# A change to a kernel

A Trainium2 kernel in Tile. Each change is traced through the code before it is run; then its result is given, and at the end why.

## The inputs

From the reference program:

~~~python
D_MODEL = 1024
BATCH = 1
SEQ = 1024
DEPTH = 2
GRID_W = 64
CTX_LEN = 256
N_MIXERS = 2
RET_HEADS = 4
RET_QK_DIM = D_MODEL // RET_HEADS
RET_V_DIM = 2 * D_MODEL // RET_HEADS
RET_CHUNK = 128
DECAY_EXP_FWD = 5.0
DECAY_EXP_BWD = 5.5
ROPE_BASE = 10000.0
CONV_WIDTH = 3
FFN_HIDDEN = -(-8 * D_MODEL // (3 * 256)) * 256
N_RET_LAYERS = (DEPTH + N_MIXERS - 1) // N_MIXERS
N_CONV_LAYERS = DEPTH // N_MIXERS
EPS = 1e-6
kernel_name = "hybrid_retention_shortconv_dit"
_drawn_inputs = setup_inputs
def setup_inputs(seed: int = 0) -> dict:
    key = jax.random.key(seed)
    ks = jax.random.split(key, 20)
    D, F = D_MODEL, FFN_HIDDEN
    nrm = jax.random.normal
    f32 = jnp.float32
    return {
        "x": nrm(ks[0], (BATCH, SEQ, D), f32),
        "c": nrm(ks[1], (BATCH, D), f32),
        "ctx": nrm(ks[2], (BATCH, CTX_LEN, D), f32),
        "c_ctx": nrm(ks[3], (D,), f32),
        "ada_w": nrm(ks[4], (DEPTH, D, 6 * D), f32) * (0.5 * D ** -0.5),
        "ada_b": nrm(ks[5], (DEPTH, 6 * D), f32) * 0.02,
        "norm_mix": 1.0 + 0.02 * nrm(ks[6], (DEPTH, D), f32),
        "norm_ffn": 1.0 + 0.02 * nrm(ks[7], (DEPTH, D), f32),
        "ret_w_qkvg": nrm(ks[8], (N_RET_LAYERS, D, 6 * D), f32) * D ** -0.5,
        "ret_w_o": nrm(ks[9], (N_RET_LAYERS, 2 * D, D), f32) * (2 * D) ** -0.5,
        "conv_w_in": nrm(ks[10], (N_CONV_LAYERS, D, 3 * D), f32) * D ** -0.5,
        "conv_w": nrm(ks[11], (N_CONV_LAYERS, CONV_WIDTH, D), f32) * CONV_WIDTH ** -0.5,
        "conv_w_out": nrm(ks[12], (N_CONV_LAYERS, D, D), f32) * D ** -0.5,
        "ffn_w1": nrm(ks[13], (DEPTH, D, F), f32) * D ** -0.5,
        "ffn_w3": nrm(ks[14], (DEPTH, D, F), f32) * D ** -0.5,
        "ffn_w2": nrm(ks[15], (DEPTH, F, D), f32) * F ** -0.5,
        "final_norm": 1.0 + 0.02 * nrm(ks[16], (D,), f32),
    }
def setup_inputs(seed=0):
    import zlib
    import numpy as np
    out = dict(_drawn_inputs(seed))
    spreads = {}
    factors = {'norm_mix': 3.885, 'norm_ffn': 6.457, 'final_norm': 2.85}
    for name, (base, spread) in spreads.items():
        noise = np.random.default_rng([zlib.crc32(name.encode()), seed]).standard_normal(out[name].shape)
        drawn = base * np.exp(spread * noise) if base else spread * noise
        out[name] = __import__('jax').numpy.asarray(drawn.astype(out[name].dtype))
    for name, factor in factors.items():
        out[name] = (out[name] * factor).astype(out[name].dtype)
    return out
~~~

## The kernel

This version passes the check below.

~~~python
from collections import deque
from contextlib import ExitStack
import numpy as np
import concourse.bass as bass
import concourse.tile as tile
from concourse import mybir
from concourse._compat import with_exitstack
from concourse.masks import make_identity
F32 = mybir.dt.float32
F32R = mybir.dt.float32r
I32 = mybir.dt.int32
AF = mybir.ActivationFunctionType
ALU = mybir.AluOpType
P = 128
D = 1024
T = 1024
CTX = 256
TB = 512
NTB = T // TB
KT = D // P
HEADS = 4
DK = 256
DV = 512
NCH = T // P
NCX = CTX // P
FH = 2816
FT = FH // P
EPS = 1e-6
R_O = ((0, 6), (6, 6), (12, 4))
R_F = ((0, 6), (6, 6), (12, 6), (18, 4))
R_C = ((0, 4), (4, 4))
C_ADAB = 0
C_NMIX = 96
C_NFFN = 112
C_FIN = 128
C_CONV = 136
N_COLS = 160
N_UNITS = 38
N_EXTRA = 6
N_TILES = 13
W_AHEAD = 8
E_GROUP = 3
@with_exitstack
def hybrid_kernel(ctx: ExitStack, tc: tile.TileContext, a: dict):
    nc = tc.nc
    const = ctx.enter_context(tc.tile_pool(name="const", bufs=1))
    up = ctx.enter_context(tc.tile_pool(name="up", bufs=N_UNITS))
    tp = ctx.enter_context(tc.tile_pool(name="tp", bufs=N_TILES))
    sm = ctx.enter_context(tc.tile_pool(name="sm", bufs=4))
    dr = ctx.enter_context(tc.tile_pool(name="dr", bufs=1, space=bass.MemoryType.DRAM))
    pp = ctx.enter_context(
        tc.tile_pool(name="pp", bufs=8, space=bass.MemoryType.PSUM, reuse_waits="tile")
    )
    def unit():
        return up.tile([P, 2, 512], F32R, tag="u", name="u")
    def raw():
        return up.tile([P, 1024], F32, tag="u", name="raw")
    def ttile():
        return tp.tile([P, 512], F32, tag="t", name="tt")
    first_phase = ExitStack()
    extra = {"e": first_phase.enter_context(tc.tile_pool(name="ep", bufs=N_EXTRA))}
    def raw2():
        return extra["e"].tile([P, 1024], F32, tag="e", name="raw2")
    def next_phase():
        first_phase.close()
        extra["l"] = ctx.enter_context(tc.tile_pool(name="lp", bufs=2 * N_EXTRA))
    def ttile2():
        return extra["l"].tile([P, 512], F32, tag="l", name="t2")
    def bank():
        return pp.tile([P, 512], F32, tag="p", name="ps")
    cols = const.tile([P, N_COLS], F32, name="cols")
    nc.sync.dma_start(cols, a["cols"])
    cc = const.tile([P, KT, 2], F32, name="cc")
    nc.sync.dma_start(cc, a["cc"])
    sc = const.tile([P, KT, 2], F32, name="sc")
    nc.scalar.activation(sc, cc, AF.Silu)
    ident = const.tile([P, P], F32, name="ident")
    make_identity(nc, ident)
    ones = const.tile([P, P], F32, name="ones")
    nc.vector.memset(ones, 1.0)
    hooks = deque()
    def nothing():
        pass
    def unit_done(n=1):
        for _ in range(n):
            if hooks:
                work = hooks.popleft()
                work()
                if work is nothing:
                    return
    def flush():
        while hooks:
            hooks.popleft()()
    def split(dst_hi, dst_lo, src, eng=None):
        nc.scalar.copy(dst_hi, src)
        (eng or nc.vector).tensor_sub(dst_lo, src, dst_hi.bitcast(F32))
    def mm3(ps, w_hi, w_lo, x_hi, x_lo, first, last, group=True):
        kw = {} if group else {"skip_group_check": True}
        nc.tensor.matmul(ps, w_hi, x_lo, start=first, stop=False, **kw)
        nc.tensor.matmul(ps, w_lo, x_hi, start=False, stop=False, **kw)
        nc.tensor.matmul(ps, w_hi, x_hi, start=False, stop=last, **kw)
    def rsqrt(dst, v, n):
        s = sm.tile([P, 8], I32, tag="rs_i", name="rs_i")
        nc.vector.tensor_scalar(
            s[:, :n], v.bitcast(I32), 1, None, op0=ALU.logical_shift_right
        )
        nc.vector.tensor_scalar(
            dst.bitcast(I32), s[:, :n], -1, 1597463007, op0=ALU.mult, op1=ALU.add
        )
        for _ in range(3):
            u = sm.tile([P, 8], F32, tag="rs_u", name="rs_u")
            nc.vector.tensor_tensor(u[:, :n], dst, dst, op=ALU.mult)
            nc.vector.scalar_tensor_tensor(
                u[:, :n], u[:, :n], -0.5, v, op0=ALU.mult, op1=ALU.mult
            )
            nc.vector.scalar_tensor_tensor(
                dst, u[:, :n], 1.5, dst, op0=ALU.add, op1=ALU.mult
            )
    def to_scale(s, gain):
        nc.vector.scalar_tensor_tensor(s, s, 1.0, gain, op0=ALU.add, op1=ALU.mult)
    def ada_raw(i, b):
        out = []
        for half in range(2):
            r = raw()
            nc.sync.dma_start(r, a["ada_w"][i, b, :, half * 1024 : (half + 1) * 1024])
            out += [r[:, k * 256 : (k + 1) * 256] for k in range(4)]
        return out
    mods = {
        (i, n): const.tile([P, KT], F32, name=f"ada_{i}_{n}")
        for i, n in ((0, 2), (0, 4), (0, 3), (0, 5), (1, 1), (1, 0), (1, 2), (1, 4), (1, 3), (1, 5))
    }
    gains = {(0, 4): C_NFFN, (1, 1): C_NMIX + 8, (1, 4): C_NFFN + 8}
    todo = deque((i, n, b) for i, n in mods for b in range(4))
    def ada_next():
        if not todo:
            return
        i, n, b = todo.popleft()
        r = ada_raw(i, n * 4 + b)
        box = []
        def rows(k0, k1):
            if k0 == 0:
                box.append(ttile()[:, :256])
                nc.vector.tensor_scalar(box[0], r[0], sc[:, 0, 0:1], None, op0=ALU.mult)
            for kt in range(max(k0, 1), k1):
                nc.vector.scalar_tensor_tensor(
                    box[0], r[kt], sc[:, kt, 0:1], box[0], op0=ALU.mult, op1=ALU.add
                )
        def over_partitions():
            ps = bank()
            for j in range(2):
                nc.tensor.matmul(
                    ps[:, j : j + 1], box[0][:, j * P : (j + 1) * P], ones[:, 0:1],
                    start=True, stop=True,
                )
            o = C_ADAB + i * 48 + n * 8 + b * 2
            out = mods[i, n][:, b * 2 : b * 2 + 2]
            nc.vector.tensor_tensor(out, ps[:, :2], cols[:, o : o + 2], op=ALU.add)
            if (i, n) in gains:
                to_scale(out, cols[:, gains[i, n] + b * 2 : gains[i, n] + b * 2 + 2])
        hooks.extend(lambda k=k: rows(k, k + 2) for k in range(0, KT, 2))
        hooks.extend([nothing, over_partitions])
    def until(ready):
        while not ready():
            hooks.popleft()()
    def urgent(work):
        hooks.extendleft(reversed(work))
    def ada_both(i, chunk, mid=nothing):
        cps = bank()
        for half in range(2):
            ps = bank()
            for e in range(2):
                r = ada_raw(i, chunk * 4 + half * 2 + e)
                for kt in range(KT):
                    nc.tensor.matmul(
                        ps[:2, e * 256 : (e + 1) * 256], sc[:, kt], r[kt],
                        start=kt == 0, stop=kt == KT - 1,
                    )
            row = ttile()
            nc.scalar.copy(row[:2], ps[:2])
            if half == 0:
                mid()
            for n in range(4):
                c = half * 4 + n
                nc.tensor.transpose(
                    cps[:, 2 * c : 2 * c + 2], row[:2, n * P : (n + 1) * P], ident[:2, :2]
                )
        out = const.tile([P, KT, 2], F32, name=f"adab_{i}_{chunk}")
        o = C_ADAB + i * 48 + chunk * 8
        nc.vector.tensor_tensor(
            out, cps[:, : 2 * KT].rearrange("p (k v) -> p k v", v=2),
            cols[:, o : o + 8].unsqueeze(2).to_broadcast([P, KT, 2]), op=ALU.add,
        )
        return out
    def sq_add(acc, h, first, n=512, eng=nc.vector):
        if first:
            nc.scalar.activation(acc[:, :n], h, AF.Square)
        else:
            s = ttile()
            nc.scalar.activation(s[:, :n], h, AF.Square)
            eng.tensor_tensor(acc[:, :n], acc[:, :n], s[:, :n], op=ALU.add)
    def rstd_diag(acc, n):
        nb = n // P
        ps = bank()
        for j in range(nb):
            nc.tensor.matmul(
                ps[:, j : j + 1], acc[:, j * P : (j + 1) * P], ones[:, 0:1],
                start=True, stop=True,
            )
        v = sm.tile([P, 8], F32, tag="rs_v", name="rs_v")
        nc.vector.tensor_scalar(
            v[:, :nb], ps[:, :nb], 1.0 / D, EPS, op0=ALU.mult, op1=ALU.add
        )
        y = sm.tile([P, 8], F32, tag="rs_y", name="rs_y")
        rsqrt(y[:, :nb], v[:, :nb], nb)
        dg = ttile()
        for j in range(nb):
            nc.vector.tensor_scalar(
                dg[:, j * P : (j + 1) * P], ident, y[:, j : j + 1], None, op0=ALU.mult
            )
        return dg
    def spread(dg, n):
        rb = bank()
        nc.tensor.matmul(rb[:, :n], ones, dg[:, :n], start=True, stop=True)
        return rb
    def modulated(dst_hi, dst_lo, h, s, sh, rb, n, eng=None):
        nc.vector.scalar_tensor_tensor(
            h, h, s, rb[:, :n], op0=ALU.mult, op1=ALU.mult
        )
        if eng is None:
            nc.scalar.activation(dst_hi, h, AF.Identity, bias=sh)
            nc.vector.scalar_tensor_tensor(
                dst_lo, h, sh, dst_hi.bitcast(F32), op0=ALU.add, op1=ALU.subtract
            )
        else:
            nc.scalar.activation(h, h, AF.Identity, bias=sh)
            split(dst_hi, dst_lo, h, eng)
    def load_raw(src, nk, alloc=raw):
        out = []
        for j in range(2):
            r = alloc()
            nc.sync.dma_start(r[:, : nk * P], src[:, j * nk * P : (j + 1) * nk * P])
            out.append(r)
        return out
    def pair_steps(out, src, nk):
        raws = []
        room = [None, 4]
        def part(j, kt, n):
            if room[1] == 4:
                room[:] = unit(), 0
            u, used = room
            s = slice(used * P, (used + n) * P)
            split(u[:, 0, s], u[:, 1, s], raws[j][:, kt * P : (kt + n) * P])
            for k in range(n):
                c = slice((used + k) * P, (used + k + 1) * P)
                out[kt + k, j] = (u[:, 0, c], u[:, 1, c])
            room[1] += n
        steps = [lambda: raws.extend(load_raw(src, nk))]
        used = 4
        for j in range(2):
            kt = 0
            while kt < nk:
                used %= 4
                n = min(4 - used, nk - kt)
                steps.append(lambda j=j, kt=kt, n=n: part(j, kt, n))
                used += n
                kt += n
        return steps
    def load_pair(src, nk):
        out = {}
        for step in pair_steps(out, src, nk):
            step()
        return out
    def grouped(steps, n):
        def run(i):
            for step in steps[i : i + n]:
                step()
        return [lambda i=i: run(i) for i in range(0, len(steps), n)]
    def product(xs, w, nk, tb, j):
        ps = bank()
        for kt in range(nk):
            x = xs[kt, tb]
            mm3(ps, *w[kt, j], x[:, 0], x[:, 1], kt == 0, kt == nk - 1)
        return ps
    def linear(xs, nk, blocks, tokens_first=False, between=None, pops=1):
        def one(w, tb, consume):
            until(lambda: len(w) == 2 * nk and all((kt, tb) in xs for kt in range(nk)))
            for j in range(2):
                consume(j, tb, product(xs, w, nk, tb, j), False)
                unit_done(pops)
        ws = {}
        def weights(n):
            if n < len(blocks) and n not in ws:
                src = blocks[n][0]
                ws[n] = src if isinstance(src, dict) else load_pair(src, nk)
        weights(0)
        if tokens_first:
            for tb in range(NTB):
                for n, (_, consume, *_) in enumerate(blocks):
                    weights(n + 1)
                    one(ws[n], tb, consume)
                if between is not None:
                    between(tb)
        else:
            for n, (_, consume, *_) in enumerate(blocks):
                weights(n + 1)
                for tb in range(NTB):
                    one(ws[n], tb, consume)
    def dram_steps(xs, src, k0, n):
        keys = [(k, tb) for tb in range(NTB) for k in range(n)]
        raws = {}
        def step(i):
            if i < len(keys):
                k, tb = keys[i]
                raws[i] = ttile()
                nc.sync.dma_start(raws[i], src(k0 + k, tb))
            if i >= 2:
                xs[keys[i - 2]] = in_parts(raws.pop(i - 2))
        return [lambda i=i: step(i) for i in range(len(keys) + 2)]
    def from_dram(xs, src, k0, n):
        for step in dram_steps(xs, src, k0, n):
            step()
    def in_parts(src):
        u = unit()
        split(u[:, 0], u[:, 1], src)
        return u
    S_X = {4: "21-11", 5: "22", 2: "11", 3: "12-22", 1: "11+22", 6: "11+12", 7: "21+22"}
    S_W = {4: "22", 5: "11+12", 2: "21+22", 3: "11", 1: "11+22", 6: "21-11", 7: "12-22"}
    S_ORDER = (4, 5, 2, 3, 1, 6, 7)
    S_AHEAD = 4
    def combined(parts, name, eng):
        if len(name) == 2:
            return parts[name]
        t = ttile()
        op = ALU.add if name[2] == "+" else ALU.subtract
        eng.tensor_tensor(t, parts[name[:2]], parts[name[3:]], op=op)
        return t
    def s_operand(xs, b, n, kt):
        name = S_X[n]
        parts = {f"{i + 1}{j + 1}": (kt + 4 * i, j) for i in range(2) for j in range(2)}
        if name in parts and parts[name] in xs:
            return xs[parts[name]]
        t = combined(
            {k: b[v] for k, v in parts.items()}, name, nc.gpsimd if kt % 2 else nc.vector
        )
        u = unit()
        split(u[:, 0], u[:, 1], t)
        return u
    def strassen(xc, blocks, tail, alloc=raw):
        seq = [(p, n) for p in range(len(blocks)) for n in S_ORDER]
        raws, ws = {}, {}
        def load(p):
            if p < len(blocks) and p not in raws:
                r = load_raw(blocks[p][0], KT, alloc)
                raws[p] = {
                    f"{j + 1}{i + 1}": r[j][:, i * 512 : (i + 1) * 512]
                    for i in range(2) for j in range(2)
                }
        def weight(i):
            if i < len(seq):
                p, n = seq[i]
                t = combined(raws[p], S_W[n], nc.vector)
                u = unit()
                split(u[:, 0], u[:, 1], t)
                ws[i] = u
        ahead = [lambda: load(0)] + [lambda i=i: weight(i) for i in range(S_AHEAD)]
        return ahead, lambda: strassen_products(xc, blocks, tail, seq, ws, load, weight)
    def strassen_products(xc, blocks, tail, seq, ws, load, weight):
        banks, m = {}, {}
        for i, (p, n) in enumerate(seq):
            consume = blocks[p][1]
            if n == S_ORDER[0]:
                load(p + 1)
                blocks[p][2]()
            if i == len(seq) - tail[0]:
                tail[1]()
            until(lambda: i in ws and len(xc[n]) == 4)
            weight(i + S_AHEAD)
            first = {4: "v", 5: "z", 1: "x", 6: "y"}.get(n)
            where = first or {2: "v", 3: "z", 7: "x"}[n]
            if first:
                banks[where] = bank()
            ps, w = banks[where], ws.pop(i)
            for kt in range(4):
                c = slice(kt * P, (kt + 1) * P)
                x = xc[n][kt]
                mm3(
                    ps, w[:, 0, c], w[:, 1, c], x[:, 0], x[:, 1],
                    first is not None and kt == 0, kt == 3, False,
                )
            if n in (4, 5, 1):
                m[n] = ttile()
                nc.scalar.copy(m[n], ps)
            if n == 2:
                consume(1, 0, ps, False)
            if n == 3:
                consume(0, 1, ps, False)
                nc.vector.tensor_sub(m[4], m[4], m[5])
                nc.vector.tensor_add(m[5], m[4], ps)
                nc.vector.tensor_sub(m[5], m[5], banks["v"])
            if n == 1:
                nc.vector.tensor_add(m[5], m[5], m[1])
            if n == 6:
                nc.vector.tensor_add(m[5], m[5], ps)
                consume(1, 1, m[5], True)
            if n == 7:
                nc.vector.tensor_add(m[4], m[4], ps)
                consume(0, 0, m[4], True)
            unit_done()
    def spilled(name, *counts, shape=(P, 512)):
        if not counts:
            return dr.tile(list(shape), F32, name=name)
        return [spilled(f"{name}_{i}", *counts[1:], shape=shape) for i in range(counts[0])]
    q_d = spilled("q_d", HEADS, 2, NTB)
    k_d = spilled("k_d", HEADS, (NCH + NCX) // 2)
    v_d = spilled("v_d", HEADS, NCH + NCX)
    g_d = spilled("g_d", HEADS, NCH)
    s_d = spilled("s_d", HEADS, NTB)
    og_d = spilled("og_d", HEADS, NTB, shape=(P, 4, 512))
    u_d = spilled("u_d", FT, NTB)
    h_d = spilled("h_d", KT, NTB)
    def piece(src):
        out = []
        for e in range(2):
            r = raw2()
            nc.sync.dma_start(r, src[:, e * 1024 : (e + 1) * 1024])
            out += [r[:, :512], r[:, 512:]]
        return out
    ct = [ttile() for _ in range(KT // 2)]
    for t, src in zip(ct, a["cxT"]):
        nc.scalar.dma_start(t, src)
    ch = [ct[kt // 2][:, (kt % 2) * CTX : (kt % 2 + 1) * CTX] for kt in range(KT)]
    acc = ttile()
    for kt, h in enumerate(ch):
        sq_add(acc, h, kt == 0, CTX)
    box = {}
    s1 = ada_both(0, 1, lambda: box.update(dg=rstd_diag(acc, CTX)))
    to_scale(s1, cols[:, C_NMIX : C_NMIX + 8].unsqueeze(2).to_broadcast([P, KT, 2]))
    ctx_blocks = [a["w_kc"][0, j] for j in range(2)]
    ctx_blocks += [a["w_v"][h // 2, h % 2] for h in range(HEADS)]
    c_raws, c_ws = {}, {}
    def ctx_load(n):
        if n < 2 * len(ctx_blocks):
            c_raws[n] = piece(ctx_blocks[n // 2][n % 2])
    def ctx_weight(b, kt):
        if b < len(ctx_blocks):
            c_ws[b, kt] = in_parts(c_raws[2 * b + kt // 4][kt % 4])
    def middle():
        rb = spread(box["dg"], CTX)
        for kt, h in enumerate(ch):
            nc.vector.scalar_tensor_tensor(
                h, h, s1[:, kt, 1:2], rb[:, :CTX], op0=ALU.mult, op1=ALU.mult
            )
        ctx_load(0)
        ctx_load(1)
        for kt in range(4):
            ctx_weight(0, kt)
    sh1 = ada_both(0, 0, middle)
    ac = {}
    for kt, h in enumerate(ch):
        if kt % 2 == 0:
            x = unit()
        ac[kt] = x[:, :, (kt % 2) * CTX : (kt % 2 + 1) * CTX]
        sh = sh1[:, kt, 1:2]
        nc.scalar.activation(ac[kt][:, 0], h, AF.Identity, bias=sh)
        nc.vector.scalar_tensor_tensor(
            ac[kt][:, 1], h, sh, ac[kt][:, 0].bitcast(F32), op0=ALU.add, op1=ALU.subtract
        )
    xr = [raw() for _ in range(KT)]
    xt = {(kt, tb): xr[kt][:, tb * TB : (tb + 1) * TB] for kt in range(KT) for tb in range(NTB)}
    xc = {n: {} for n in S_ORDER}
    def load_x(tb):
        for kt in range(KT):
            nc.sync.dma_start(xt[kt, tb], a["xT"][kt, tb])
    def x_hooks(tb):
        box = {}
        def sq(k2):
            if k2 == 0:
                box["acc"] = ttile()
            for kt in (2 * k2, 2 * k2 + 1):
                sq_add(box["acc"], xt[kt, tb], kt == 0, TB, nc.gpsimd)
        def diag():
            box["dg"] = rstd_diag(box["acc"], TB)
        def mod(k2):
            if k2 == 0:
                box["rb"] = spread(box["dg"], TB)
            for kt in (2 * k2, 2 * k2 + 1):
                h = xt[kt, tb]
                nc.vector.scalar_tensor_tensor(
                    h, h, s1[:, kt, 0:1], box["rb"], op0=ALU.mult, op1=ALU.mult
                )
                nc.scalar.activation(h, h, AF.Identity, bias=sh1[:, kt, 0:1])
        return (
            [lambda k2=k2: sq(k2) for k2 in range(4)],
            [nothing, diag, nothing, nothing] + [lambda k2=k2: mod(k2) for k2 in range(4)],
        )
    def x_operand(n, kt):
        xc[n][kt] = s_operand({}, xt, n, kt)
    def operand_hooks(n):
        return [lambda kt=kt: x_operand(n, kt) for kt in range(4)]
    kdec = const.tile([P, HEADS, NCH + NCX, 2], F32, name="kdec")
    nc.scalar.dma_start(kdec, a["kdec"])
    odec = const.tile([P, HEADS, 2], F32, name="odec")
    nc.scalar.dma_start(odec, a["odec"])
    lg = [
        [float(np.float32(np.log1p(-np.exp2(-e - h)))) for e in (5.0, 5.5)]
        for h in range(HEADS)
    ]
    steps = NCX + NCH
    vs, qh, kh, sh, st, s_hl, part, loaded, gates = {}, {}, {}, {}, {}, {}, {}, {}, {}
    ss = [sm.tile([P, NCH], F32, name=f"ss{h}", bufs=1) for h in range(HEADS)]
    ys = [sm.tile([P, NCH], F32, name=f"ys{h}", bufs=1) for h in range(HEADS)]
    def chunk(n, d):
        return NCH + n if n < NCX else (n - NCX if d == 0 else NCH + NCX - 1 - n)
    def get(key, src):
        if key not in loaded:
            t = ttile2() if key[0] == "v" else ttile()
            nc.sync.dma_start(t, src)
            loaded[key] = t
    def load_update(h, n, d):
        c = chunk(n, d)
        get(("k", h, c // 2, d), k_d[h][c // 2])
        get(("v", h, c), v_d[h][c])
    def load_read(h, n, d):
        c = chunk(n, d)
        for m in range(2):
            get(("q", h, c // 4, m), q_d[h][m][c // 4])
        if d == 0:
            get(("s", h, c // 4), s_d[h][c // 4])
            get(("v", h, c), v_d[h][c])
    def value(h, c):
        if (h, c) not in vs:
            v = loaded["v", h, c]
            t = unit()
            nc.scalar.copy(t[:, 0], v)
            nc.gpsimd.tensor_sub(t[:, 1], v, t[:, 0].bitcast(F32))
            vs[h, c] = t
    def prepare_update(h, n, d):
        c = chunk(n, d)
        k = loaded["k", h, c // 2, d][:, (c % 2) * DK : (c % 2 + 1) * DK]
        kd = kdec[:, h, c, d : d + 1]
        t = tp.tile([P, 2, DK], F32R, tag="t", name="kh")
        nc.scalar.activation(t[:, 0], k, AF.Copy, scale=kd)
        nc.vector.scalar_tensor_tensor(
            t[:, 1], k, kd, t[:, 0].bitcast(F32), op0=ALU.mult, op1=ALU.subtract
        )
        kh[h, n, d] = t
        value(h, c)
    def prepare_read(h, n, d):
        if d == 0:
            value(h, chunk(n, d))
    def prepare_queries(h, n, d):
        c = chunk(n, d)
        if (h, c // 4) not in qh:
            qh[h, c // 4] = []
            for m in range(2):
                t = unit()
                split(t[:, 0], t[:, 1], loaded["q", h, c // 4, m])
                qh[h, c // 4].append(t)
        if d == 0 and (h, c // 4) not in sh:
            t = unit()
            split(t[:, 0], t[:, 1], loaded["s", h, c // 4])
            sh[h, c // 4] = t
    def update(h, n, d):
        c = chunk(n, d)
        if n == 0:
            st[d] = [bank(), bank()]
        v, k = vs[h, c], kh[h, n, d]
        for m in range(2):
            mm3(
                st[d][m], k[:, 0, m * P : (m + 1) * P], k[:, 1, m * P : (m + 1) * P],
                v[:, 0], v[:, 1], n == 0, True, n == 0,
            )
        if n >= NCX - 1:
            f = float(np.exp((n - NCX + 1) * P * lg[h][d]))
            s_hl[d] = []
            for m in range(2):
                s = unit()
                nc.scalar.activation(s[:, 0], st[d][m], AF.Copy, scale=f)
                nc.vector.scalar_tensor_tensor(
                    s[:, 1], st[d][m], f, s[:, 0].bitcast(F32),
                    op0=ALU.mult, op1=ALU.subtract,
                )
                s_hl[d].append(s)
    def read(h, n, d):
        c = chunk(n, d)
        q = qh[h, c // 4]
        t0 = slice((c % 4) * P, (c % 4 + 1) * P)
        ops = bank()
        for m in range(2):
            mm3(
                ops, q[m][:, 0, t0], q[m][:, 1, t0],
                s_hl[d][m][:, 0], s_hl[d][m][:, 1], m == 0, m == 1 and d == 1,
            )
        if d == 0:
            v, s = vs[h, c], sh[h, c // 4]
            mm3(ops, s[:, 0, t0], s[:, 1, t0], v[:, 0], v[:, 1], False, True)
        od = odec[:, h, d : d + 1]
        if (h, c) not in part:
            ob = ttile2()
            nc.scalar.activation(ob, ops, AF.Copy, scale=od)
            part[h, c] = ob
            return
        o = part[h, c]
        nc.vector.scalar_tensor_tensor(o, ops, od, o, op0=ALU.mult, op1=ALU.add)
        sq = ttile()
        nc.scalar.activation(sq, o, AF.Square, accum_out=ss[h][:, c : c + 1])
    def rms(h):
        vv = sm.tile([P, 8], F32, tag="rs_v", name="rs_v")
        nc.vector.tensor_scalar(vv, ss[h], 1.0 / DV, EPS, op0=ALU.mult, op1=ALU.add)
        rsqrt(ys[h], vv, NCH)
    def gate(h, c):
        if c < NCH:
            gt = ttile()
            nc.sync.dma_start(gt, g_d[h][c])
            gates[h, c] = gt
    def finish(h, c):
        gt = gates[h, c]
        nc.vector.scalar_tensor_tensor(
            gt, part[h, c], ys[h][:, c : c + 1], gt, op0=ALU.mult, op1=ALU.mult
        )
        ot = bank()
        for b in range(4):
            nc.tensor.transpose(ot[:, b * P : (b + 1) * P], gt[:, b * P : (b + 1) * P], ident)
        og = ttile()
        nc.scalar.copy(og, ot)
        t0 = (c % 4) * P
        nc.scalar.dma_start(
            og_d[h][c // 4][:, :, t0 : t0 + P], og.rearrange("p (b t) -> p b t", b=4)
        )
        gate(h, c + 2)
    def og_of(k, tb):
        return og_d[k // 4][tb][:, k % 4]
    seq = [(None, [(0, n) for n in range(NCX)])]
    for h in range(HEADS):
        for n in range(NCX, steps):
            if n < steps - 1:
                nxt = [(h, n)]
            else:
                nxt = [(h + 1, m) for m in range(NCX)] if h + 1 < HEADS else []
            seq.append(((h, n), nxt))
    def ahead(i, on_read, on_update, d):
        if i < len(seq):
            if seq[i][0] is not None:
                on_read(*seq[i][0], d)
            for u in seq[i][1]:
                on_update(*u, d)
    def start():
        for i in range(3):
            for d in range(2):
                ahead(i, load_read, load_update, d)
        for d in range(2):
            ahead(0, prepare_read, prepare_update, d)
    def no_update(h, n, d):
        pass
    def ctx_out(b, t, ps):
        out = ttile()
        nc.scalar.copy(out, ps)
        if b >= 2:
            nc.scalar.dma_start(v_d[b - 2][NCH + t], out)
            return
        for e in range(2):
            nc.scalar.dma_start(
                k_d[2 * b + e][NCH // 2][:, t * DK : (t + 1) * DK], out[:, e * DK : (e + 1) * DK]
            )
    def ctx_layer(tail):
        load_x(0)
        ctx_load(2)
        load_x(1)
        for kt in range(4, KT):
            ctx_weight(0, kt)
        for b in range(len(ctx_blocks)):
            ps = [bank() for _ in range(NCX)]
            if b == len(ctx_blocks) - 1:
                urgent(tail)
            for kt in range(KT):
                if kt % 4 == 0:
                    ctx_load(2 * b + 3 + kt // 4)
                ctx_weight(b + 1, kt)
                w = c_ws.pop((b, kt))
                for t in range(NCX):
                    x = ac[kt][:, :, t * P : (t + 1) * P]
                    mm3(ps[t], x[:, 0], x[:, 1], w[:, 0], w[:, 1], kt == 0, kt == KT - 1)
                if kt % 2 == 1:
                    unit_done(2 if b > 1 and kt % 4 == 1 else 1)
            for t in range(NCX):
                ctx_out(b, t, ps[t])
    T_ORDER = (4, 2, 6, 3, 5, 1, 7)
    T_PIECE = {4: "22", 2: "21", 6: "11", 5: "12"}
    def by_tokens(blocks):
        seq = [(p, n) for p in range(len(blocks)) for n in T_ORDER]
        raws, ws = {}, {}
        def load(i):
            if i < len(seq) and seq[i][1] in T_PIECE:
                p, n = seq[i]
                name = T_PIECE[n]
                raws[p, name] = piece(blocks[p][0][int(name[0]) - 1, int(name[1]) - 1])
        def weight(i, kt):
            if i < len(seq):
                p, n = seq[i]
                parts = {k: r[kt] for (b, k), r in raws.items() if b == p}
                ws[i, kt] = in_parts(combined(parts, S_W[n], nc.vector))
        def loads():
            load(0)
            load(1)
        ahead = [loads] + [lambda kt=kt: weight(0, kt) for kt in range(4)]
        return ahead, lambda at={}: by_tokens_products(blocks, seq, ws, load, weight, at)
    def by_tokens_products(blocks, seq, ws, load, weight, at):
        banks, pa, pb = {}, {}, {}
        for i, (p, n) in enumerate(seq):
            if i in at:
                at[i]()
            load(i + 2)
            until(lambda: len(xc[n]) == 4 and len(ws) >= 4)
            consume = blocks[p][1]
            w = [ws.pop((i, kt)) for kt in range(4)]
            for t in range(4):
                weight(i + 1, t)
                own = n in (4, 6, 3, 1)
                if own:
                    banks[t] = bank()
                ps = banks[t]
                for kt in range(4):
                    x = xc[n][kt][:, :, t * P : (t + 1) * P]
                    mm3(
                        ps, x[:, 0], x[:, 1], w[kt][:, 0], w[kt][:, 1],
                        own and kt == 0, kt == 3, False,
                    )
                if n == 4:
                    pa[t] = ttile()
                    nc.scalar.copy(pa[t], ps)
                if n == 2:
                    consume(1, t, ps, False)
                    pb[t] = ttile()
                    nc.vector.tensor_sub(pb[t], pa[t], ps)
                if n in (6, 3, 1):
                    nc.vector.tensor_add(pb[t], pb[t], ps)
                if n in (3, 7):
                    nc.vector.tensor_add(pa[t], pa[t], ps)
                if n == 5:
                    consume(0, 4 + t, ps, False)
                    nc.vector.tensor_sub(pa[t], pa[t], ps)
                if n == 1:
                    consume(1, 4 + t, pb[t], True)
                if n == 7:
                    consume(0, t, pa[t], True)
                unit_done()
            blocks[p][2](n)
    def turned(h, c0, k2):
        ps = bank()
        for e in range(2):
            for m in range(2):
                o = e * DK + m * P
                nc.tensor.transpose(ps[:, o : o + P], k2[m][:, e * P : (e + 1) * P], ident)
        t = ttile()
        nc.scalar.copy(t, ps)
        nc.scalar.dma_start(k_d[h][c0 // 2], t)
    def scores(h, tb, qs, ks):
        ps = bank()
        for c in range(4):
            o = c * P
            for m in range(2):
                nc.tensor.matmul(
                    ps[:, o : o + P], ks[m][:, o : o + P], qs[m][:, o : o + P],
                    start=m == 0, stop=m == 1,
                )
        t = ttile()
        nc.vector.tensor_tensor(
            t.rearrange("p (c i) -> p c i", c=4), ps.rearrange("p (c i) -> p c i", c=4),
            mask[:, h].unsqueeze(1).to_broadcast([P, 4, P]), op=ALU.mult,
        )
        nc.scalar.dma_start(s_d[h][tb], t)
    rope = {}
    def load_rope():
        rope["t"] = [raw(), raw()]
        for e in range(2):
            nc.scalar.dma_start(rope["t"][e], a["rope"][:, e])
        mask_t = ttile()
        nc.scalar.dma_start(mask_t, a["mask"])
        rope["mask"] = mask_t.rearrange("p (h i) -> p h i", h=HEADS)
    def rotary(alloc, done):
        early = {}
        def consume(j, tb, ps, own):
            cos, sin = (r[:, tb * TB : (tb + 1) * TB] for r in rope["t"])
            if not own:
                early[tb] = ttile(), ttile()
                for t, f in zip(early[tb], (cos, sin)):
                    nc.vector.tensor_tensor(t, ps, f, op=ALU.mult)
                return
            c, s = early.pop(tb)
            t = ttile()
            nc.gpsimd.tensor_tensor(t, ps, sin if j else cos, op=ALU.mult)
            nc.gpsimd.tensor_tensor(ps, ps, cos if j else sin, op=ALU.mult)
            def sums():
                r = alloc()
                out = [r[:, :TB], r[:, TB:]]
                if j:
                    nc.vector.tensor_sub(out[0], c, t)
                    nc.vector.tensor_add(out[1], s, ps)
                else:
                    nc.vector.tensor_sub(out[0], t, s)
                    nc.vector.tensor_add(out[1], ps, c)
                done(tb, out)
            urgent([nothing, sums])
        return consume
    def head_blocks(h):
        qs = {}
        def queries(tb, out):
            qs[tb] = out
            for m in range(2):
                nc.scalar.dma_start(q_d[h][m][tb], out[m])
        def keys(tb, ks):
            def both():
                for e in range(2):
                    turned(h, tb * 4 + e * 2, [k[:, e * 2 * P : (e + 1) * 2 * P] for k in ks])
            hooks.extend([lambda: scores(h, tb, qs[tb], ks), both])
        return [
            (a["w_q"][h], rotary(raw2, queries), nothing),
            (a["w_k"][h], rotary(raw, keys), nothing),
        ]
    def valued(p):
        def consume(j, c, ps, own):
            t = ps
            if not own:
                t = ttile()
                nc.scalar.copy(t, ps)
            nc.scalar.dma_start(v_d[2 * p + j][c], t)
        return consume
    def gated(p):
        def consume(j, c, ps, own):
            t = ps if own else ttile()
            nc.scalar.activation(t, ps, AF.Silu)
            nc.scalar.dma_start(g_d[2 * p + j][c], t)
        return consume
    def between(n):
        if n in (4, 6, 5, 7):
            ada_next()
    (sq0, mod0), (sq1, mod1) = x_hooks(0), x_hooks(1)
    hooks.extend(sq0 + mod0)
    for f, g in zip(sq1, operand_hooks(4)):
        hooks.extend([f, g])
    hooks.extend(operand_hooks(2) + mod1)
    for n in T_ORDER[2:]:
        hooks.extend(operand_hooks(n))
    v_ahead, v_products = by_tokens(
        [(a["w_v"][p], valued(p), between if p else lambda n: None) for p in range(2)]
    )
    qk_ahead, qk_products = strassen(
        xc, [x for h in range(HEADS) for x in head_blocks(h)], (S_AHEAD, lambda: urgent(g_ahead)), raw2
    )
    g_ahead, g_products = by_tokens([(a["w_g"][p], gated(p), between) for p in range(2)])
    last = 2 * len(T_ORDER) - 1
    def close():
        next_phase()
        start()
    ctx_layer(v_ahead)
    v_products({last - 1: load_rope, last: lambda: urgent(qk_ahead)})
    mask = rope["mask"]
    qk_products()
    rope.clear()
    g_products({last: close})
    xs_first, w_first = {}, {}
    n_first = R_O[0][1]
    for i, (r, _) in enumerate(seq):
        for d in range(2):
            ahead(i, read, update, d)
            ahead(i + 1, prepare_read, prepare_update, d)
            ahead(i + 2, prepare_queries, no_update, d)
            ahead(i + 3, load_read, load_update, d)
            unit_done(2 if i >= len(seq) - 4 else 1)
            if i == len(seq) - W_AHEAD and d == 0:
                hooks.extend(pair_steps(w_first, a["w_o"][:, : n_first * 256], n_first))
                hooks.extend(grouped(dram_steps(xs_first, og_of, 0, n_first), 2))
        if r is not None and r[1] == steps - 1:
            h = r[0]
            rms(h)
            for c in range(2):
                gate(h, c)
            hooks.extend([nothing] * 2)
            hooks.extend(lambda h=h, c=c: finish(h, c) for c in range(NCH))
    first = {}
    for n in range(4):
        until(lambda: len(w_first) == 2 * n_first and len(xs_first) == NTB * n_first)
        first[n // 2, n % 2] = product(xs_first, w_first, n_first, n // 2, n % 2)
        unit_done(2)
    H = {}
    def out_proj(src, ranges, w, gate, consume, residual, keep=True, pre=None, early=None, then=()):
        accs = [ttile() for _ in range(NTB)]
        o = 0
        given = pre or early
        def load_h(pr):
            if pr < KT // 2:
                for tb in range(NTB):
                    for kt in (2 * pr, 2 * pr + 1):
                        H[kt, tb] = ttile() if pr == 0 else ttile2()
                        nc.sync.dma_start(H[kt, tb], residual(kt, tb))
        H.clear()
        load_h(0)
        hooks.append(lambda: load_h(1))
        for r, (k0, n) in enumerate(ranges):
            final = r == len(ranges) - 1
            xs, w_next = given
            if not final:
                given = {}, {}
                k1, n1 = ranges[r + 1]
                o1 = o + n * 1024
                hooks.extend(pair_steps(given[1], w[:, o1 : o1 + n1 * 256], n1))
                hooks.extend(dram_steps(given[0], src, k1, n1))
            if r == len(ranges) - 2:
                hooks.extend(then)
            blocks = []
            for pr in range(4):
                def add(j, tb, ps, _, pr=pr, r=r, final=final):
                    kt = pr * 2 + j
                    if j == 0 and tb == 0 and not final:
                        ada_next()
                    if r == 0 and j == 0 and tb == 0 and pr:
                        urgent([lambda: load_h(pr + 1)])
                    until(lambda: (kt, tb) in H)
                    h = H[kt, tb]
                    nc.vector.scalar_tensor_tensor(
                        h, ps, gate[:, kt : kt + 1], h, op0=ALU.mult, op1=ALU.add
                    )
                    if final:
                        sq_add(accs[tb], h, kt == 0)
                        if keep:
                            nc.scalar.dma_start(h_d[kt][tb], h)
                blocks.append([w[:, o : o + n * 256], add])
                o += n * 256
            if r == 0 and pre is not None:
                for (tb, j), ps in w_next.items():
                    blocks[0][1](j, tb, ps, False)
                blocks.pop(0)
            else:
                blocks[0][0] = w_next
            def between(tb):
                box = {}
                def diag():
                    box["dg"] = rstd_diag(accs[tb], TB)
                def bank_of(i, step):
                    if i == 0:
                        box["rb"] = spread(box["dg"], TB)
                    step(box["rb"])
                steps = [lambda i=i, f=f: bank_of(i, f) for i, f in enumerate(consume(tb))]
                hooks.extend([nothing] * (1 - tb) + [diag, nothing] + [nothing] * (1 - tb) + steps)
            linear(xs, n, blocks, final, between if final else None, 2 if final else 3)
    def h_of(kt, tb):
        return h_d[kt][tb]
    def u_of(k, tb):
        return u_d[k][tb]
    def early_steps(src, w, n):
        xs, ws = {}, {}
        steps = pair_steps(ws, w[:, : n * 256], n) + dram_steps(xs, src, 0, n)
        return (xs, ws), grouped(steps, E_GROUP)
    def modulator(xs, s, sh):
        def one(kt, tb, rb):
            x = unit()
            modulated(
                x[:, 0], x[:, 1], H[kt, tb], s[:, kt : kt + 1], sh[:, kt : kt + 1], rb, TB,
                nc.gpsimd if kt % 3 == 1 else nc.vector,
            )
            xs[kt, tb] = x
        return lambda tb: [lambda rb, kt=kt: one(kt, tb, rb) for kt in range(KT)]
    def up_layer(xs, w_plain, blocks, n_plain, tail):
        tiles = dict(H)
        xc = {n: {} for n in S_ORDER}
        def operands(n):
            def one(kt):
                xc[n][kt] = s_operand(xs, tiles, n, kt)
            return [lambda kt=kt: one(kt) for kt in range(4)]
        ahead, products = strassen(xc, blocks[n_plain:], (7, lambda: hooks.extend(tail)))
        hooks.extend(operands(4) + ahead)
        for n in (3, 1, 6, 7):
            hooks.extend(operands(n))
        plain = [(w_plain, *blocks[0][1:])] + blocks[1:n_plain]
        linear(xs, KT, plain, True, None, 4)
        for n in (5, 2):
            for f in operands(n):
                f()
        products()
        flush()
    def ffn(i, xs, w_plain, consume, keep, then=()):
        sv = {}
        def pair(pr):
            def act(j, tb, ps, own):
                t = ps if own else ttile()
                nc.scalar.activation(t, ps, AF.Silu)
                sv[pr, j, tb] = t
            def mul(j, tb, ps, own):
                t = sv.pop((pr, j, tb))
                nc.vector.tensor_tensor(t, t, ps, op=ALU.mult)
                nc.scalar.dma_start(u_d[pr * 2 + j][tb], t)
            return [(a["w1"][i, pr], act, ada_next if pr % 2 else nothing), (a["w3"][i, pr], mul, nothing)]
        early, tail = early_steps(u_of, a[f"w2_{i}"], R_F[0][1])
        up_layer(xs, w_plain, [x for pr in range(FT // 2) for x in pair(pr)], 2, tail)
        out_proj(u_of, R_F, a[f"w2_{i}"], mods[i, 5], consume, h_of, keep, None, early, then)
    fx, w_plain = {}, {}
    out_proj(
        og_of, R_O, a["w_o"], mods[0, 2], modulator(fx, mods[0, 4], mods[0, 3]),
        lambda kt, tb: a["xT"][kt, tb], pre=(xs_first, first),
        then=grouped(pair_steps(w_plain, a["w1"][0, 0], KT), 2),
    )
    xs, w_conv = {}, {}
    ffn(
        0, fx, w_plain, modulator(xs, mods[1, 1], mods[1, 0]), True,
        grouped(pair_steps(w_conv, a["w_ci"][1, 0], KT), 2),
    )
    def conv_tap(k, ft):
        o = C_CONV + k * 8 + ft
        return cols[:, o : o + 1]
    cx = {}
    def conv_blocks(pr):
        def gates_c(j, tb, ps, own):
            t = ps
            if not own:
                t = ttile()
                nc.scalar.copy(t, ps)
            cx[pr, j, tb] = t
        def gated_x(j, tb, ps, own):
            t = cx[pr, j, tb]
            nc.vector.tensor_tensor(t, t, ps, op=ALU.mult)
        def conv(j, tb, ps, own):
            ft = pr * 2 + j
            y = ttile()
            x, other = cx[pr, j, tb], cx[pr, j, 1 - tb]
            nc.scalar.activation(y, x, AF.Copy, scale=conv_tap(1, ft))
            pieces = [(0, y[:, 1:], x[:, : TB - 1]), (2, y[:, : TB - 1], x[:, 1:])]
            if tb == 0:
                pieces.append((2, y[:, TB - 1 :], other[:, :1]))
            else:
                pieces.append((0, y[:, :1], other[:, TB - 1 :]))
            for k, dst, src in pieces:
                nc.vector.scalar_tensor_tensor(
                    dst, src, conv_tap(k, ft), dst, op0=ALU.mult, op1=ALU.add
                )
            nc.vector.tensor_tensor(y, y, ps, op=ALU.mult)
            nc.scalar.dma_start(u_d[ft][tb], y)
        return [
            (a["w_ci"][1, pr], gates_c, nothing), (a["w_ci"][2, pr], gated_x, nothing),
            (a["w_ci"][0, pr], conv, nothing),
        ]
    early, tail = early_steps(u_of, a["w_co"], R_C[0][1])
    up_layer(xs, w_conv, [x for pr in range(4) for x in conv_blocks(pr)], 2, tail)
    fx, w_plain = {}, {}
    out_proj(
        u_of, R_C, a["w_co"], mods[1, 2], modulator(fx, mods[1, 4], mods[1, 3]), h_of,
        early=early, then=grouped(pair_steps(w_plain, a["w1"][1, 0], KT), 2),
    )
    def result(tb):
        def one(kt, rb):
            t = ttile()
            nc.vector.scalar_tensor_tensor(
                t, H[kt, tb], cols[:, C_FIN + kt : C_FIN + kt + 1], rb,
                op0=ALU.mult, op1=ALU.mult,
            )
            nc.sync.dma_start(a["outT"][kt * P : (kt + 1) * P, tb * TB : (tb + 1) * TB], t)
        return [lambda rb, kt=kt: one(kt, rb) for kt in range(KT)]
    ffn(1, fx, w_plain, result, False)
    flush()
def _constants():
    tok = np.arange(T)
    n = DK // 4
    freqs = (10000.0 ** (-np.arange(n) / n)).astype(np.float32)
    ang = np.concatenate(
        [pos.astype(np.float32)[None] * freqs[:, None] for pos in (tok // 64, tok % 64)]
    ).astype(np.float64)
    rope = np.stack([np.cos(ang), np.sin(ang)], axis=1)
    h = np.arange(HEADS)
    lf = np.log1p(-np.exp2(-5.0 - h)).astype(np.float32).astype(np.float64)
    lb = np.log1p(-np.exp2(-5.5 - h)).astype(np.float32).astype(np.float64)
    scale = DK**-0.5
    p = np.arange(P)
    kdec = np.zeros((P, HEADS, NCH + NCX, 2), np.float64)
    for c in range(NCH):
        i = (c * P + p)[:, None]
        kdec[:, :, c, 0] = np.exp(-(i + 1) * lf) * scale
        kdec[:, :, c, 1] = np.exp((i - T) * lb) * scale
    for c in range(NCX):
        i = (c * P + p)[:, None]
        kdec[:, :, NCH + c, 0] = np.exp((CTX - 1 - i) * lf) * scale
        kdec[:, :, NCH + c, 1] = np.exp(i * lb) * scale
    odec = np.stack([np.exp((p[:, None] + 1) * lf), np.exp((P - p[:, None]) * lb)], axis=2)
    j, i = p[:, None, None], p[None, None, :]
    both = np.where(j < i, 1.0, np.where(j == i, 2.0, np.exp((j - i) * (lf + lb)[None, :, None])))
    mask = both * np.exp(-(j + 1) * lf[None, :, None]) * scale
    return {
        "rope": rope.astype(np.float32),
        "kdec": kdec.astype(np.float32),
        "odec": odec.astype(np.float32),
        "mask": mask.astype(np.float32).reshape(P, -1),
    }
def _blocks(w, nk):
    return w.reshape(nk, P, -1, 2, P).transpose(2, 1, 3, 0, 4).reshape(-1, P, nk * 256)
def _col(v):
    return v.reshape(-1, KT, P).transpose(2, 0, 1).reshape(P, -1)
def _layout(i):
    w = i["ret_w_qkvg"][0]
    perm = np.arange(DK).reshape(2, 2, DK // 4).transpose(1, 0, 2).reshape(-1)
    wq = [w[:, h * DK : (h + 1) * DK][:, perm] for h in range(HEADS)]
    wk = [w[:, D + h * DK : D + (h + 1) * DK][:, perm] for h in range(HEADS)]
    def pieces(x):
        x = x.reshape(2, 4, P, -1, 2, 512).transpose(3, 4, 0, 2, 1, 5)
        return x.reshape(-1, 2, 2, P, 2048)
    def rows(w2, ranges):
        return np.concatenate(
            [
                _blocks(w2[k0 * P : (k0 + n) * P], n).transpose(1, 0, 2).reshape(P, -1)
                for k0, n in ranges
            ], axis=1,
        )
    arrays = {
        "xT": i["x"][0].reshape(NTB, TB, KT, P).transpose(2, 0, 3, 1),
        "cxT": i["ctx"][0].reshape(CTX, KT // 2, 2, P).transpose(1, 3, 2, 0)
        .reshape(KT // 2, P, 2 * CTX),
        "cc": np.stack([_col(i["c"][0]), _col(i["c_ctx"])], axis=2),
        "cols": np.concatenate(
            [_col(i["ada_b"]), _col(i["norm_mix"]), _col(i["norm_ffn"]), _col(i["final_norm"]),
             _col(i["conv_w"][0])], axis=1,
        ),
        "ada_w": np.stack(
            [x.reshape(KT, P, -1, 256).transpose(2, 1, 0, 3).reshape(-1, P, KT * 256)
             for x in i["ada_w"]]
        ),
        "w_q": np.concatenate([_blocks(x, KT) for x in wq]),
        "w_k": np.concatenate([_blocks(x, KT) for x in wk]),
        "w_kc": pieces(np.concatenate(wk, axis=1)),
        "w_v": pieces(w[:, 2 * D : 4 * D]),
        "w_g": pieces(w[:, 4 * D :]),
        "w_o": rows(i["ret_w_o"][0], R_O),
        "w1": np.stack([_blocks(x, KT) for x in i["ffn_w1"]]),
        "w3": np.stack([_blocks(x, KT) for x in i["ffn_w3"]]),
        "w2_0": rows(i["ffn_w2"][0], R_F),
        "w2_1": rows(i["ffn_w2"][1], R_F),
        "w_ci": _blocks(i["conv_w_in"][0], KT).reshape(3, 4, P, KT * 256),
        "w_co": rows(i["conv_w_out"][0], R_C),
    }
    arrays.update(_constants())
    return {k: np.ascontiguousarray(v) for k, v in arrays.items()}
def kernel(**inputs):
    import concourse.bacc as bacc
    from concourse.bass_utils import run_bass_kernel_spmd
    given = _layout({k: np.asarray(v) for k, v in inputs.items()})
    nc = bacc.Bacc("TRN2", target_bir_lowering=False, num_devices=1)
    arrays, aps = {}, {}
    for name, v in given.items():
        arrays[f"in_{name}"] = v
        aps[name] = nc.dram_tensor(
            f"in_{name}", v.shape, mybir.dt.from_np(v.dtype), kind="ExternalInput"
        ).ap()
    aps["outT"] = nc.dram_tensor("out_T", (D, T), F32, kind="ExternalOutput").ap()
    with tile.TileContext(nc) as tc:
        hybrid_kernel(tc, aps)
    r = run_bass_kernel_spmd(nc, [arrays], core_ids=[0])
    return np.ascontiguousarray(r.results[0]["out_T"].T)[None]
~~~

## The check

Each version is built for the chip and then run in the instruction-level simulator with its race detector on. The run must end, and the outputs must be finite and agree with the reference within bounds. A version can fail by a data race, a semaphore race, a deadlock, NaN or inf, wrong values, a read of memory that it has not written, or a refusal by the build. The simulator fills memory that was never written with NaN and refuses most reads of bytes that still belong to an earlier tile. Tile gives a tile its slot at its first write; tiles of one tag take their slots in the order in which the code first writes them, while other ready work may be reordered; a deadlock over slots is found when the kernel is built. The race detector takes semaphore waits and drains, with what follows from them, as order. Queue order serves between TensorE's matmuls and transposes, except in the row-tile case below; on another engine it does not order a compute instruction's write after an earlier compute instruction's read, whatever the distance. It also counts as data races, when nothing orders them, two engines on one PSUM bank and 32-partition quadrant, reads included; two matmuls from different row tiles of one tiling mode into one bank and quadrant; and two Pool instructions in which different Q7 cores both read or both write the same 16 partitions, the cores being counted from each operand's start partition. A wait on an engine's compute instruction covers its earlier compute instructions. Most reads of SBUF or PSUM bytes last written under another tensor's name are refused, padding included.

## Change 1, to the kernel above

~~~diff
--- before.py
+++ after.py
@@ -135,8 +135,7 @@
         if not todo:
             return
         i, n, b = todo.popleft()
-        r = ada_raw(i, n * 4 + b)
-        box = []
+        r, box = [], []
         def rows(k0, k1):
             if k0 == 0:
                 box.append(ttile()[:, :256])
@@ -157,7 +156,8 @@
             nc.vector.tensor_tensor(out, ps[:, :2], cols[:, o : o + 2], op=ALU.add)
             if (i, n) in gains:
                 to_scale(out, cols[:, gains[i, n] + b * 2 : gains[i, n] + b * 2 + 2])
-        hooks.extend(lambda k=k: rows(k, k + 2) for k in range(0, KT, 2))
+        hooks.extend([lambda: r.extend(ada_raw(i, n * 4 + b)), nothing])
+        hooks.extend(lambda k=k: rows(k, k + 4) for k in (0, 4))
         hooks.extend([nothing, over_partitions])
     def until(ready):
         while not ready():
@@ -911,7 +911,7 @@
             for pr in range(4):
                 def add(j, tb, ps, _, pr=pr, r=r, final=final):
                     kt = pr * 2 + j
-                    if j == 0 and tb == 0 and not final:
+                    if j == 0 and tb == 0 and not final and pr:
                         ada_next()
                     if r == 0 and j == 0 and tb == 0 and pr:
                         urgent([lambda: load_h(pr + 1)])
@@ -989,7 +989,7 @@
                 t = sv.pop((pr, j, tb))
                 nc.vector.tensor_tensor(t, t, ps, op=ALU.mult)
                 nc.scalar.dma_start(u_d[pr * 2 + j][tb], t)
-            return [(a["w1"][i, pr], act, ada_next if pr % 2 else nothing), (a["w3"][i, pr], mul, nothing)]
+            return [(a["w1"][i, pr], act, ada_next), (a["w3"][i, pr], mul, nothing)]
         early, tail = early_steps(u_of, a[f"w2_{i}"], R_F[0][1])
         up_layer(xs, w_plain, [x for pr in range(FT // 2) for x in pair(pr)], 2, tail)
         out_proj(u_of, R_F, a[f"w2_{i}"], mods[i, 5], consume, h_of, keep, None, early, then)
~~~

### Trace

1. The hunks in order.
 - In `ada_next`, `r, box = [], []` replaces the immediate `ada_raw`. The two 4 KiB `"u"` tiles (38 slots) are no longer requested at the call.
 - Hooks per call become load, `nothing`, `rows(0,4)`, `rows(4,8)`, `nothing`, `over_partitions`.
 - In `out_proj`, `and pr` drops the call for pr 0 of each non-final range.
 - In `ffn`, `ada_next` now goes with every pair instead of odd ones.

2. Do the closures hold? `i, n, b` are locals of one `ada_next` call and are not rebound, so a late lambda sees its own values. `r.extend(ada_raw(...))` gives 2 x 4 = 8 slices. `rows(0,4)` writes `box[0]` from `r[0]` and then does kt 1..3; `rows(4,8)` has `max(4,1)`, so kt 4..7. All eight kt are summed once. Hooks run in queue order, and `urgent` only inserts in front, so the load precedes the rows.

3. Is every block of `mods` still computed? `todo` holds 10 x 4 = 40 items.
 - `v_products`: p = 1 only, n in 4,6,5,7: 4. `g_products`: 8. Sum 12, items 0..11: (0,2), (0,4), (0,3).
 - First `out_proj`, R_O: two non-final ranges x pr 1..3 = 6, sum 18. With `pre`, pr 0 is called directly and skips.
 - ffn 0: `linear` takes `(_, consume, *_)` for the two plain blocks, so pair 0 never calls; pairs 1..10 call: 10, sum 28 (formerly 5).
 - Its `out_proj`, R_F: 3 x 3 = 9, sum 37.
 - Conv `out_proj`, R_C: 1 x 3, sum 40.
 The supply is exactly 40. The earlier count of 12+8+5+12+4 = 41 covered it with one spare.

4. Is each written before its reader is traced? (0,5) is items 12..15, (1,1) 16..19, (1,0) 20..23, (1,2) 24..27. All are issued by the end of ffn 0's up layer (28), whose `flush()` runs every hook before the gate (0,5) and the modulator read them. (1,4) and (1,3) are 28..35, issued in ffn 0's `out_proj` and flushed by the conv `up_layer`. (1,5) is 36..39; its last three come from the conv `out_proj` and are flushed by ffn 1's up layer before the final `out_proj`. Items 0..11 keep six hooks each, popped singly in the attention loop, so their positions are unchanged.

5. Does draining lag in `out_proj`? A 6-to-6 range queues 5 pair steps, 14 dram steps, load_h and 18 ada hooks, against 16 calls of `unit_done(3)`. The two `nothing`s per item cut some pops short, but 24 ada hooks became 18. Operand loads stand before the ada hooks, and `until` forces them. Remainders are emptied by later ranges or `flush`.

6. Can `"u"` slots deadlock? In ffn 0's Strassen phase the operands hold 28: 20 made in five new sets plus 8 kept from `xs`. After product 0 of a block, four weights wait, four raws are held, and the ada pair makes 38. The next `weight(i + S_AHEAD)` can take the slot of `ws[i+1]`, whose matmuls need no later `"u"` tile. So no cycle forms. Even pairs repeat the layout of odd ones, with 6 hooks over 14 pops per pair, so items do not pile up.

7. The tightest spot is the end of `v_products`: xc 28 + rope 2 leaves 8. At n = 1 the four current weights, one next weight, the ada pair and another next weight fill them. The following `weight(i + 1, 2)` waits for either `rows(0,4)` or the remaining matmuls of n = 1; neither reads a tile requested later in that tag. In `"t"`, pa 4 + pb 4 + mask 1 + combined 1 + `box` 1 = 11 of 13. It closes.

8. In the first query blocks the pair is loaded at about product 3 and read by product 10, before the first key `raw()`. In attention `box` now lives from the third hook to the sixth, a subset of the old span. PSUM use stays at one bank at the sixth hook.

9. Are the engine operands new? The DMA, `scalar_tensor_tensor` and matmul calls keep their shapes; only their places move, and Tile derives the waits.

10. Weighing: no fault found. The riskiest change is the exact count of 40 with deferred loads; `flush()` at the end of `up_layer` and the count in step 3 close it. Residual risk lies in slot pressure on 38 units. The forecast is a pass.

Verdict before the run: it passes the check (chance of passing: 86 in 100).

### Result

The version passed the check.

## Why change 1 passed

A near version deadlocked:

~~~text
DeadlockException: Deadlock detected!
Tile raw2_3360 (needed by I-3361, InstTensorTensor from kernel.py::800) is waiting for a slot of tag 'e' of pool 'ep' (bufs=6); all of that tag's slots are held by raw2_2706, raw2_2731, raw2_3033, raw2_3058, raw2_3336, raw2_3338.
Tile tt_3408 (needed by I-3410, InstTensorTensor from kernel.py::787) is waiting for a slot of tag 't' of pool 'tp' (bufs=13); all of that tag's slots are held by tt_2358, tt_3198, tt_3221, tt_3243, tt_3244, tt_3262, tt_3263, tt_3269, tt_3314, tt_3333, tt_3358, tt_3383, tt_3407.
If the tiles on a line above must be live at the same time, raise bufs= for their tag or give some of them another tag.
[cut]
~~~

From that version to this one:

~~~diff
--- before.py
+++ after.py
@@ -158,5 +158,5 @@
                 to_scale(out, cols[:, gains[i, n] + b * 2 : gains[i, n] + b * 2 + 2])
         hooks.extend([lambda: r.extend(ada_raw(i, n * 4 + b)), nothing])
-        hooks.extend(lambda k=k: rows(k, k + 2) for k in range(0, KT, 2))
+        hooks.extend(lambda k=k: rows(k, k + 4) for k in (0, 4))
         hooks.extend([nothing, over_partitions])
     def until(ready):
@@ -833,5 +833,5 @@
         return consume
     def between(n):
-        if n in (4, 6, 3, 5, 7):
+        if n in (4, 6, 5, 7):
             ada_next()
     (sq0, mod0), (sq1, mod1) = x_hooks(0), x_hooks(1)
@@ -912,5 +912,5 @@
                 def add(j, tb, ps, _, pr=pr, r=r, final=final):
                     kt = pr * 2 + j
-                    if j == 0 and tb == 0 and not final and pr % 2:
+                    if j == 0 and tb == 0 and not final and pr:
                         ada_next()
                     if r == 0 and j == 0 and tb == 0 and pr:
~~~

The place most at risk is tag `'e'` with 6 slots in `qk_products`. Query sums take `raw2()` tiles that stay held until the queued `scores` hook reads them. That hook sits at the tail of `hooks`, behind whatever `ada_next` left there.

After `v_products`, the near version's five calls of eight hooks leave 21 hooks by count; four calls of six leave 9. Before head 2's first query sum, 35 pops occur, and 18 of them go to `urgent` entries. That leaves 17 for the queue. With 21 ahead, head 0's `scores` is not reached; with 9 ahead and four key hooks, 13 fit.

The message agrees: raw2_2706, raw2_3033 and raw2_3360 are each 327 apart, likely one head. So the holders are likely two heads' queries plus one weight pair, raw2_3336 and raw2_3338. The `'t'` line is likely a consequence.

`rows(k, k + 4)` for `(0, 4)` and `if n in (4, 6, 5, 7)` keep the backlog small. The rule comes from code and message: a slot is freed only when its tile's last use, here a read in a later hook, has finished. Which of these two lines alone would suffice was not run.

On a chip. No chip run of this version is shown, and a pass in the simulator leaves that open.

The trace in hindsight. The forecast was right. Step 4 came nearest, with "Items 0..11 keep six hooks each": two hooks added, two `rows` removed, so the backlog before `qk_products` matches the old kernel. The trace never followed tag `'e'` or the `scores` hooks; step 8 only timed the `ada` pair.

Step 4's "popped singly in the attention loop" is false: items 0..3 drain in `v_products` and `qk_products`, items 4..10 drain in `g_products`, and only item 11, queued at the end of `g_products`, is popped in the loop.

Step 5's "against 16 calls" does not hold for the first range of `R_O`: `blocks.pop(0)` leaves 12.

The counts 40 and 41 recount correctly up to the conv `out_proj`, but step 3's "The supply is exactly 40" is false: the up layer of ffn 1 calls `ada_next` ten more times (formerly five) before (1,5) is read, so 40 was not the limit that step 10 feared. The 38 units of step 6 recount correctly. The pass settles the `"u"` and `"t"` slot doubts of steps 6, 7 and 10 for the build.

To carry over. When deferred work is added to a shared hook queue, count the hooks left against the pops available, and check every pool tag whose tiles wait for a hook queued behind them, not only the tags that the new hooks use.
